# A change to a kernel

A Trainium2 kernel in raw Bass. Each change is traced through the code before it is run; then its result is given, and at the end why.

## The inputs

From the reference program:

~~~python
D_MODEL = 1024
BATCH = 1
SEQ = 1024
DEPTH = 1
CHUNK = 64
EPS = 1e-6
GDN_HEADS = 8
GDN_DK = 64
GDN_DV = 64
CONV_K = 4
GDN_QK = GDN_HEADS * GDN_DK
GDN_V = GDN_HEADS * GDN_DV
GDN_CONV_W = 2 * GDN_QK + GDN_V
FOX_HEADS = 8
FOX_DH = 64
FOX_W = FOX_HEADS * FOX_DH
Q_BLOCK = 128
N_BRANCH = 2
SPLIT_SIZES = (GDN_CONV_W, GDN_V, GDN_HEADS, GDN_HEADS,
               FOX_W, FOX_W, FOX_W, FOX_W, FOX_HEADS,
               N_BRANCH * D_MODEL)
D_IN = sum(SPLIT_SIZES)
kernel_name = "hybrid_gdn_fox_gated_merge"
_drawn_inputs = setup_inputs
def setup_inputs(seed: int = 0) -> dict:
    key = jax.random.key(seed)
    ks = jax.random.split(key, 20)
    f32 = jnp.float32
    nrm = lambda k, shape, scale: jax.random.normal(k, shape, f32) * scale
    gain = lambda k, shape: 1.0 + 0.02 * jax.random.normal(k, shape, f32)
    dt = jnp.exp(jax.random.uniform(ks[5], (DEPTH, GDN_HEADS), f32,
                                    math_log(0.001), math_log(0.1)))
    return {
        'x': jax.random.normal(ks[0], (BATCH, SEQ, D_MODEL), f32),
        'norm_w': gain(ks[1], (DEPTH, D_MODEL)),
        'w_in': nrm(ks[2], (DEPTH, D_MODEL, D_IN), D_MODEL ** -0.5),
        'gate_b': nrm(ks[3], (DEPTH, N_BRANCH * D_MODEL), 0.02),
        'conv_w': nrm(ks[4], (DEPTH, CONV_K, GDN_CONV_W), CONV_K ** -0.5),
        'a_log': jnp.log(jax.random.uniform(ks[6], (DEPTH, GDN_HEADS), f32, 1.0, 16.0)),
        'dt_bias': dt + jnp.log(-jnp.expm1(-dt)),
        'gdn_norm_w': gain(ks[7], (DEPTH, GDN_DV)),
        'f_bias': 2.0 + 0.1 * jax.random.normal(ks[8], (DEPTH, FOX_HEADS), f32),
        'fox_qn_w': gain(ks[9], (DEPTH, FOX_DH)),
        'fox_kn_w': gain(ks[10], (DEPTH, FOX_DH)),
        'fox_on_w': gain(ks[11], (DEPTH, FOX_DH)),
        'w_up_gdn': nrm(ks[12], (DEPTH, GDN_V, D_MODEL), GDN_V ** -0.5),
        'w_up_fox': nrm(ks[13], (DEPTH, FOX_W, D_MODEL), FOX_W ** -0.5),
        'w_out': nrm(ks[14], (DEPTH, D_MODEL, D_MODEL), D_MODEL ** -0.5),
        'final_norm_w': gain(ks[15], (D_MODEL,)),
    }
def setup_inputs(seed=0):
    import zlib
    import numpy as np
    out = dict(_drawn_inputs(seed))
    spreads = {}
    factors = {'norm_w': 3.235,
     'gate_b': 8.0,
     'gdn_norm_w': 8.0,
     'f_bias': 3.153,
     'fox_qn_w': 8.0,
     'fox_kn_w': 8.0,
     'fox_on_w': 8.0,
     'final_norm_w': 2.86}
    for name, (base, spread) in spreads.items():
        noise = np.random.default_rng([zlib.crc32(name.encode()), seed]).standard_normal(out[name].shape)
        drawn = base * np.exp(spread * noise) if base else spread * noise
        out[name] = __import__('jax').numpy.asarray(drawn.astype(out[name].dtype))
    for name, factor in factors.items():
        out[name] = (out[name] * factor).astype(out[name].dtype)
    return out
~~~

## The kernel

This version passes the check below. Parts that the changes do not touch are left out, as marked.

~~~python
import math
from contextlib import ExitStack
import concourse.bass as bass
from concourse import mybir
F32 = mybir.dt.float32
F32R = mybir.dt.float32r
I32 = mybir.dt.int32
ALU = mybir.AluOpType
ACT = mybir.ActivationFunctionType
ds = bass.ds
P = 128
HALF = 512
# ... lines 13 to 16 left out
C = 64
LN_SCALE = -0.5 * math.log(64.0)
def program(nc, x, norm_w, w_in, gate_b, conv_w, a_log, dt_bias, gdn_norm_w, f_bias,
# ... lines 20 to 24 left out
    PAIRS = H // 2
# ... lines 26 to 29 left out
    COL_B = COL_Z + HW
    COL_A = COL_B + H
    COL_FOX = COL_A + H
    COL_F = COL_FOX + 4 * HW
    COL_GATE = COL_F + H
    QKV_T = QKV // P
    N_GDN = QKV_T + PAIRS
    N_FOX = 4 * PAIRS
    assert S == 2 * HALF and NT == 8 and KT == 8 and PAIRS == 4 and QKV_T == 12
    w_view = w_in[0].rearrange("(k p) n -> p k n", p=P)
    up_view = [w_up_gdn[0].rearrange("(k p) n -> p k n", p=P), w_up_fox[0].rearrange("(k p) n -> p k n", p=P)]
    rows_dram = nc.dram_tensor("rows_scratch", [3, H, S], F32, kind="Internal").ap()
    y_dram = nc.dram_tensor("y_scratch", [PAIRS * P, S], F32, kind="Internal").ap()
    m_dram = nc.dram_tensor("m_scratch", [D, S], F32, kind="Internal").ap()
    fox_dram = nc.dram_tensor("fox_scratch", [(N_FOX + PAIRS) * P, S], F32, kind="Internal").ap()
    ln_dram = nc.dram_tensor("ln_scratch", [2, H, S], F32, kind="Internal").ap()
    er_dram = nc.dram_tensor("er_scratch", [H, S], F32, kind="Internal").ap()
    fr_dram = nc.dram_tensor("fr_scratch", [PAIRS, 2, 2, S], F32, kind="Internal").ap()
    kk_dram = nc.dram_tensor("kk_scratch", [P, C, C], F32, kind="Internal").ap()
    ee_dram = nc.dram_tensor("ee_scratch", [P, C, C], F32, kind="Internal").ap()
    tt_dram = nc.dram_tensor("tt_scratch", [P, C, C], F32, kind="Internal").ap()
    kk_tile = kk_dram.rearrange("(h t c) j i -> t (c j) h i", h=H, c=2)
    ee_heads = ee_dram.rearrange("(b a x) j i -> b a j x i", b=2, a=PAIRS)
    tt_chunk = tt_dram.rearrange("(b a x) j i -> b x j a i", b=2, a=PAIRS)
    ctx = ExitStack()
    with ctx:
        def sem(name):
            return ctx.enter_context(nc.semaphore(name))
        def sb(name, shape, dt=F32, where=ctx):
            return where.enter_context(nc.sbuf_tensor(name, shape, dt))
        pj = ctx.enter_context(nc.psum_tensor("pj", [P, 2, HALF], F32))
        pa = ctx.enter_context(nc.psum_tensor("pa", [P, 2, HALF], F32))
        pb = ctx.enter_context(nc.psum_tensor("pb", [P, 2, HALF], F32))
        pc = ctx.enter_context(nc.psum_tensor("pc", [P, 2, HALF], F32))
        h_hi = sb("h_hi", [P, KT, S], F32R)
        h_lo = sb("h_lo", [P, KT, S], F32R)
        w_raw = sb("w_raw", [P, 2, KT, P])
# ... lines 67 to 72 stand in the diff
        eps_t = vecs[:, 0:1]
        gdn_nw = vecs[:, 1:2]
        fox_nw = {"q": vecs[:, 2:3], "k": vecs[:, 3:4], "o": vecs[:, 4:5]}
        sgn, bias_raw, bias_s, alog_raw, coef = (vecs[:, 5 + n:6 + n] for n in range(5))
        sel = sb("sel", [P, 32])
        tmp = sb("tmp", [P, S])
        consts_loaded = sem("consts_loaded")
        w_loaded = [sem("w_loaded0"), sem("w_loaded1")]
        w_hi_done = sem("w_hi_done")
        w_ready = sem("w_ready")
        pj_done = sem("pj_done")
        pj_free = sem("pj_free")
        SMALL_DMAS = 3
        def load_w(sp, m, col, slot):
            if not (isinstance(m, int) and m < 2):
                sp.wait_ge(w_ready, m - 1)
            sp.dma_start(w_raw[:, slot], w_view[:, :, ds(col, P)]).then_inc(w_loaded[slot], 16)
        def loads_of(m2, slot):
            return 16 * (m2 + 1) + (16 * (SMALL_DMAS - 1) if slot == 0 else 0)
        def split_hi(act, m, m2, slot):
            act.wait_ge(w_loaded[slot], loads_of(m2, slot))
            if not (isinstance(m, int) and m < 2):
                act.wait_ge(pj_done, 2 * (m - 1))
            nc.scalar.activation(w_hi[:, slot], w_raw[:, slot], ACT.Copy).then_inc(w_hi_done, 1)
        def split_lo(dve, m, slot):
            dve.wait_ge(w_hi_done, m + 1)
            nc.vector.tensor_tensor(w_lo[:, slot], w_raw[:, slot], w_hi[:, slot].bitcast(F32),
                                    ALU.subtract).then_inc(w_ready, 1)
        def project(pe, n, slot, half, k, banks=2):
            if k == 0:
                if half == 0:
                    pe.wait_ge(w_ready, n + 1)
                pe.wait_ge(pj_free, 2 * n + half + 3 - banks)
            o = pj[:, half * (banks - 1)]
            cols = slice(HALF * half, HALF * half + HALF)
            nc.tensor.matmul(o, w_hi[:, slot, k], h_hi[:, k, cols], start=(k == 0), stop=False)
            nc.tensor.matmul(o, w_hi[:, slot, k], h_lo[:, k, cols], start=False, stop=False)
            last = nc.tensor.matmul(o, w_lo[:, slot, k], h_hi[:, k, cols], start=False, stop=(k == KT - 1))
            if k == KT - 1:
                last.then_inc(pj_done, 1)
        outer = ctx.enter_context(ExitStack())
        with ExitStack() as same_place:
            qkv_r = sb("qkv_r", [P, QKV_T, S], F32R, where=same_place)
        qkv = sb("qkv", [P, QKV_T, S], where=outer)
        zg = sb("zg", [P, PAIRS, S], where=outer)
        st = outer.enter_context(ExitStack())
        big = sb("big", [P, C * C], where=st)
        att = sb("att", [P, C * C], where=st)
        xc = sb("xc", [P, CONV - 1 + S], where=st)
        ebuf = sb("ebuf", [P, S], where=st)
        rows_in = sb("rows_in", [P, P], where=st)
        stat = sb("stat", [P, NT], where=st)
        mq = sb("mq", [P, 4, C], where=st)
        rr = sb("rr", [P, 3, C], where=st)
        tokq = sb("tokq", [P, 3, C], where=st)
        tok3 = sb("tok3", [P, 4, 2 * NT, PAIRS], where=st)
# ... lines 129 to 135 stand in the diff
        xt, xs, nw_bc = qkv[:, 0:NT], qkv[:, NT:NT + 4], ebuf[:, :]
        u_row, e_row, sp_row, keep_row = (big[:, S * n:S * n + S] for n in range(4))
        crow = att[:, 0:S]
        k_sq = zg[:, :, :]
        q_sq = att[:, :].rearrange("p (a s) -> p a s", a=PAIRS)
        kk_st = att[:, :].rearrange("p (a s) -> p a s", a=PAIRS)[:, 2:4]
        lnrow = tmp[:, :]
        fst = xc[:, CONV - 1:].rearrange("p (a s) -> p a s", a=2)
        tm = zg[:, :, :].rearrange("p a (j i) -> p (a j) i", i=C)
        dk = big[:, :].rearrange("p (j i) -> p j i", i=C)
        de = att[:, :].rearrange("p (j i) -> p j i", i=C)
        ktail = big[:, :].rearrange("p (x a d) -> p x a d", x=2 * NT, a=PAIRS)
        at = att[:, :].rearrange("p (x a i) -> p x a i", x=2 * NT, a=PAIRS)
        tinv = tmp[:, :].rearrange("p (n c a i) -> p n c a i", n=2, c=2, a=PAIRS)
        from_keys = mq[:, :, :]
        zeroed = sem("zeroed")
        masks = sem("masks")
        x_loaded = [sem(f"x_loaded{t}") for t in range(NT)]
        nw_loaded = sem("nw_loaded")
        rstd_step = sem("rstd_step")
        xs_done = sem("xs_done")
        x_turned = sem("x_turned")
        h_hi_done = sem("h_hi_done")
        h_done = sem("h_done")
        vec_step = sem("vec_step")
        row_act = sem("row_act")
        row_dve = sem("row_dve")
        rows_stored = sem("rows_stored")
        conv_step = sem("conv_step")
        exp_done = sem("exp_done")
        silu_step = sem("silu_step")
        sq_done = sem("sq_done")
        ssq_mm = sem("ssq_mm")
        ln_done = sem("ln_done")
        ln_stored = sem("ln_stored")
        mq_loaded = sem("mq_loaded")
        r_done = sem("r_done")
        tokq_done = sem("tokq_done")
# ... lines 174 to 230 left out
        SUBS = C - 2
# ... lines 232 to 242 left out
        def tok_cols(t):
            return slice(P * t, P * t + P)
        def half_rows(n):
            return slice(DH * n, DH * n + DH)
        def chunk_cols(x):
            return slice(C * x, C * x + C)
# ... lines 249 to 252 left out
        def o_banks(t):
            return pc if t % 2 == 0 else pa
# ... lines 255 to 258 left out
        with nc.Block() as block:
            @block.sync
            def _(sp):
# ... lines 262 to 290 left out
                def store_kk(g):
                    sp.wait_ge(kk_out, g + 1)
                    for t2 in range(2):
                        src = kk_st[:, g % 2, HALF * t2:HALF * t2 + HALF].rearrange("p (h i) -> p h i", i=C)
# ... lines 295 to 305 left out
                for n, src in enumerate((rows_dram[0], rows_dram[1], ln_dram[0])):
                    sp.dma_start(mq[:, n], src.rearrange("h (n i) -> (h n) i", i=C)).then_inc(mq_loaded, 16)
# ... lines 308 to 320 left out
                sp.dma_start(mq[:, 3], ln_dram[1].rearrange("h (n i) -> (h n) i", i=C)).then_inc(mq_loaded, 16)
# ... lines 322 to 324 left out
                sp.dma_start(er_dram.rearrange("h (n i) -> (h n) i", i=C), tokq[:, 0]).then_inc(er_stored, 16)
# ... lines 326 to 334 left out
                def load_er(t):
# ... lines 336 to 339 left out
                    for b in range(2):
                        sp.dma_start(er_slot(t)[half_rows(b)],
                                     er_dram[PAIRS * b:PAIRS * b + PAIRS, tok_cols(t)].partition_broadcast(DH)
# ... lines 343 to 383 left out
            def _(pool):
# ... lines 385 to 394 left out
                link(nc.gpsimd.memset(blk_ones[:, :], 0.0))
                link(nc.gpsimd.memset(blk_ones[0:DH, 0:DH], 1.0))
                link(nc.gpsimd.memset(blk_ones[DH:P, DH:P], 1.0))
# ... lines 398 to 400 left out
                def keep_lower(buf, made, keep):
                    for part in range(2):
                        rows = buf[:, 32 * part:32 * part + 32]
                        pool.wait_ge(made, part + 1)
                        nc.gpsimd.affine_select(rows, rows, pattern=[[-1, 32], [1, C]], base=-32 * part, channel_multiplier=0,
# ... lines 406 to 408 left out
                for t in range(NT):
                    pool.wait_ge(o_out, 3 * t + 3)
                    nc.gpsimd.tensor_tensor(vt_r[:, :, tok_cols(t)], vt[:, :, tok_cols(t)], kt_r[:, :, tok_cols(t)].bitcast(F32),
                                            ALU.subtract).then_inc(pool_part, 1)
            @block.scalar
            def _(act):
# ... lines 415 to 428 left out
                def high(t):
                    for b in range(2):
                        act.wait_ge(x_turned, 2 * t + b + 1)
                        nc.scalar.activation(h_hi[:, 4 * b:4 * b + 4, P * t:P * t + P],
                                             turn_banks[t % 2][:, b].rearrange("p (k c) -> p k c", c=P), ACT.Copy).then_inc(h_hi_done, 1)
# ... lines 434 to 440 left out
                nc.scalar.activation(w_hi[:, 0, :, 0:ROWS], w_raw[:, 0, :, 0:ROWS], ACT.Copy).then_inc(w_hi_done, 1)
# ... lines 442 to 452 left out
                def take_rows(half):
                    act.wait_ge(pj_done, 2 * half + 1)
                    nc.scalar.activation(u_row[0:ROWS, HALF * half:HALF * half + HALF], (pj, pc)[half][0:ROWS, 0], ACT.Identity,
                                         bias=bias_s[0:ROWS], scale=sgn[0:ROWS]).then_inc(pj_free, 1)
                def take_half(half, psum, count):
                    act.wait_ge(pj_done, count)
                    nc.scalar.activation(xc[:, CONV - 1 + HALF * half:CONV - 1 + HALF * half + HALF],
                                         psum, ACT.Copy).then_inc(pj_free, 1)
# ... lines 461 to 465 left out
                take_half(1, pc[:, 1], 4)
# ... lines 467 to 479 left out
                def take_spill(n, half):
# ... lines 481 to 487 left out
                    nc.scalar.activation(stage, pj[:, half], ACT.Copy).then_inc(pj_free, 1)
# ... lines 489 to 492 left out
                    act.wait_ge(conv_step, CONV * n)
                    act.wait_ge(silu_step, 2 * (n - 1))
                    nc.scalar.activation(ebuf[:, :], qkv[:, TILE_M[n]], ACT.Exp, scale=-1.0).then_inc(exp_done, 1)
                    if n < N_CONV:
                        take_half(0, pj[:, 0], 2 * n + 3)
                    else:
                        take_spill(N_Z, 0)
                    act.wait_ge(silu_step, 2 * (n - 1) + 1)
                    nc.scalar.activation(ebuf[:, :], ebuf[:, :], ACT.Ln).then_inc(exp_done, 1)
                    act.wait_ge(exp_done, 3 * (n - 1) + 2)
                    nc.scalar.activation(ebuf[:, :], ebuf[:, :], ACT.Exp, scale=-1.0).then_inc(exp_done, 1)
                def squares(n):
                    act.wait_ge(silu_step, 2 * n)
                    src, dst = (kt, k_sq) if n <= PAIRS else (qt, q_sq)
                    if n == PAIRS + 1:
                        act.wait_ge(rows_stored, 48)
                    if n == PAIRS + 3:
                        act.wait_ge(kk_stored[0], 64)
                        act.wait_ge(kk_stored[1], 64)
                    p = (n - 1) % PAIRS
                    nc.scalar.activation(dst[:, p], src[:, p], ACT.Square).then_inc(sq_done, 1)
                def log_sums(n):
                    act.wait_ge(ssq_mm, n + 1)
                    if n:
                        act.wait_ge(ln_stored, 32)
                    nc.scalar.activation(lnrow, pa[:, :, :].rearrange("p a s -> p (a s)"), ACT.Ln, bias=eps_t).then_inc(ln_done, 1)
                def take_kk(g):
                    act.wait_ge(kk_mm, g + 1)
                    if g < 2:
                        act.wait_ge(rows_stored, 48)
                    else:
                        act.wait_ge(kk_stored[g % 2], 32)
                    src = pb if g % 2 == 0 else pc
                    nc.scalar.activation(kk_st[:, g % 2].rearrange("p (t b x) -> p b t x", t=2, b=2),
                                         src[:, :, :].rearrange("p b (t x) -> p b t x", t=2), ACT.Copy).then_inc(kk_out, 1)
                def exp_wide(buf, before, done):
                    for part in range(2):
                        act.wait_ge(pool_part, before + part + 1)
# ... lines 531 to 537 stand in the diff
                        squares(n - 1)
                    if n == 2 * PAIRS + 1:
                        squares(n - 2)
                        squares(n - 1)
                    if n == 6:
                        log_sums(0)
                        take_kk(0)
                        take_kk(1)
                    if n == 7:
                        take_kk(2)
                        take_kk(3)
                    if n == 8:
                        act.wait_ge(r_done, 3)
                        nc.scalar.activation(tokq[:, 0], rr[:, 0], ACT.Exp).then_inc(tokq_done, 1)
                        nc.scalar.activation(tokq[:, 1], rr[:, 1], ACT.Exp, bias=mq[:, 0, C - 1:C], scale=-1.0).then_inc(tokq_done, 1)
                        nc.scalar.activation(tokq[:, 2], mq[:, 1], ACT.Exp).then_inc(tokq_done, 1)
                        nc.scalar.activation(glv[:, :], mq[:, 0, C - 1:C], ACT.Exp).then_inc(tokq_done, 1)
                    if n == 10:
                        log_sums(1)
                    if n == 12:
                        exp_wide(big, 0, dk_exp)
                    if n == 12:
                        act.wait_ge(r_done, 5)
                        act.wait_ge(tok_mm, 1)
                        nc.scalar.activation(tokq[:, 0], rr[:, 2], ACT.Exp).then_inc(er_exp, 1)
                    silu_act(n)
                def tile_operands(t):
                    act.wait_ge(k_turned, t + 1)
                    for x in (2 * t, 2 * t + 1):
                        for p in range(PAIRS):
                            last = nc.scalar.activation(ktail[:, x, p], pa[:, p // 2, chunk_cols(2 * (x % 2) + p % 2)], ACT.Copy,
                                                        scale=tok3[:, 1, x, p:p + 1])
                    last.then_inc(kv_scaled, 1)
                    act.wait_ge(v_turned1, t + 1)
                    for x in (2 * t, 2 * t + 1):
                        for p in range(PAIRS):
                            for b in range(2):
                                last = nc.scalar.activation(vt[half_rows(b), p, chunk_cols(x)],
                                                            pc[half_rows(0), b, chunk_cols(PAIRS * (x % 2) + p)],
                                                            ACT.Copy, scale=tok3[half_rows(0), 2 + b, x, p:p + 1])
# ... lines 578 to 599 left out
                def o_norms(t):
                    o_t, sq_t, rs_t = (buf[:, :, tok_cols(t)] for buf in (qt, vt, kt))
                    act.wait_ge(ossq_mm, t + 1)
                    nc.scalar.activation(rs_t, o_banks(t)[:, 0].rearrange("p (a c) -> p a c", c=P), ACT.Ln, bias=eps_t,
# ... lines 604 to 611 left out
                for t in range(NT):
# ... lines 613 to 623 left out
                    nc.scalar.activation(by_bank(qt[:, :, tok_cols(t)]), o_banks(t)[:, :, 0:2 * P].rearrange("p g (a c) -> p g a c", c=P),
                                         ACT.Copy).then_inc(o_out, 1)
                    act.wait_ge(o_out, 3 * t + 1)
                    nc.scalar.activation(vt[:, :, tok_cols(t)], qt[:, :, tok_cols(t)], ACT.Square).then_inc(o_out, 1)
                    act.wait_ge(o_out, 3 * t + 2)
                    nc.scalar.activation(kt_r[:, :, tok_cols(t)], vt[:, :, tok_cols(t)], ACT.Copy).then_inc(o_out, 1)
# ... lines 630 to 635 left out
            def _(dve):
# ... lines 637 to 723 left out
                def substitute(count):
                    for _ in range(count):
# ... lines 726 to 728 left out
                        w = C - 1 - j
                        part = tmp[:, 0:j * w].rearrange("p (c i) -> p c i", i=w)
                        dve.wait_ge(m_step, 2 * j - 1)
                        nc.vector.tensor_tensor(part, tm[:, j:j + 1, j + 1:C].broadcast_to([P, j, w]),
                                                tm[:, 0:j, j:j + 1].broadcast_to([P, j, w]), ALU.mult).then_inc(m_step, 1)
                        dve.wait_ge(m_step, 2 * j)
                        nc.vector.tensor_tensor(tm[:, 0:j, j + 1:C], tm[:, 0:j, j + 1:C], part, ALU.add).then_inc(m_step, 1)
                        done[0] += 1
                def spread(buf, part, left, right, done):
                    js = slice(32 * part, 32 * part + 32)
                    nc.vector.tensor_tensor(buf[:, js], left.unsqueeze(1).broadcast_to([P, 32, C]),
                                            right[:, js].unsqueeze(2).broadcast_to([P, 32, C]), ALU.subtract).then_inc(done, 1)
                for n in range(1, N_CONV + 1):
# ... lines 742 to 753 left out
                    if n == 12:
                        dve.wait_ge(tok_mm, 1)
                        nc.vector.tensor_copy(tok3[:, :, :, :].rearrange("p n x a -> p (n x a)"),
                                              pc[:, 0, 0:4 * C])
                        nc.vector.tensor_copy(gl[:, :, :].rearrange("p n a -> p (n a)"), pc[:, 1, 0:C])
# ... lines 759 to 766 left out
                def tile_scores(t):
# ... lines 768 to 770 left out
                    nc.vector.tensor_tensor(scores, pb[:, :, 0:PAIRS * C].rearrange("p g (x i) -> p g x i", x=2), scores,
                                            ALU.mult).then_inc(at_done, 1)
                def scale_q(t):
                    dve.wait_ge(er_loaded[t % 2], 32 * (t // 2) + 32)
                    dve.wait_ge(kq_mm, t + 1)
                    nc.vector.tensor_tensor(qt[:, :, tok_cols(t)], qt[:, :, tok_cols(t)], er_slot(t),
# ... lines 777 to 784 left out
                for n in range(N_Z, N_G):
# ... lines 786 to 793 left out
                    if n == KQ_AT + NT - 1:
                        assert done[0] == SUBS
                        dve.wait_ge(m_step, 2 * SUBS + 1)
                        nc.vector.memset(tm.rearrange("p j i -> p (j i)")[:, 0:C * C:C + 1], 1.0).then_inc(m_step, 1)
# ... lines 798 to 830 left out
                def o_scale(t):
                    o_t = qt[:, :, tok_cols(t)]
                    dve.wait_ge(ors_done, 2 * t + 2)
                    nc.vector.tensor_tensor(o_t, o_t, kt[:, :, tok_cols(t)], ALU.mult).then_inc(o_normed, 1)
# ... lines 835 to 862 left out
            def _(pe):
# ... lines 864 to 873 left out
                def project_half(n, half):
# ... lines 875 to 878 left out
                    o = (pj, pc)[half][used, n]
# ... lines 880 to 916 left out
                    for half in range(2):
                        for p in range(PAIRS):
                            last = nc.tensor.matmul(pa[32 * p:32 * p + 32, half], sel[:, :],
                                                    src[:, p, HALF * half:HALF * half + HALF], start=True, stop=True)
                    last.then_inc(ssq_mm, 1)
                def key_products(o, t, col):
                    for p in range(PAIRS):
                        for b in range(2):
                            for c in range(2):
                                cols = chunk_cols(2 * t + c)
                                last = nc.tensor.matmul(o[half_rows(c), b, col + C * p:col + C * p + C],
                                                        kt[half_rows(b), p, cols], kt[half_rows(b), p, cols],
                                                        start=True, stop=True)
                    return last
                def kk(g):
                    if g >= 2:
                        pe.wait_ge(kk_out, g - 1)
                    o = pb if g % 2 == 0 else pc
                    key_products(o, 2 * g, 0)
                    key_products(o, 2 * g + 1, PAIRS * C).then_inc(kk_mm, 1)
                for n in range(2, N_CONV + 1):
                    project_tile(n)
                    if n == 6:
                        head_sums(0, k_sq)
                        kk(0)
                        kk(1)
                    if n == 7:
                        kk(2)
                        kk(3)
                    if n == 11:
                        pe.wait_ge(tokq_done, 5)
                        pe.wait_ge(kk_out, 4)
                        perm = ident[:, :].rearrange("p (b a n) -> p b n a", b=2, a=PAIRS)
                        for b in range(2):
                            nc.tensor.matmul(pc[half_rows(b), 0, 0:C], tokq[:, 0], perm[:, b], start=True, stop=True)
                            nc.tensor.matmul(pc[half_rows(0), 0, chunk_cols(2 + b)], tokq[:, 2], perm[:, b],
                                             start=True, stop=True)
                            for p in range(0, PAIRS, 2):
                                nc.tensor.matmul(pc[half_rows(side(b, p)), 0, C:2 * C].rearrange("p (n a) -> p n a", a=PAIRS)[:, :, p:p + 2],
                                                 tokq[:, 1], perm[:, b, :, p:p + 2], start=True, stop=True)
                        last = nc.tensor.matmul(pc[:, 1, 0:C].rearrange("p (n a) -> p a n", a=PAIRS), blk_ones[:, :],
                                                glr[:, 0].rearrange("p (a n) -> p a n", a=PAIRS), start=True, stop=True)
                        last.then_inc(tok_mm, 1)
                    if n == 10:
                        head_sums(1, q_sq)
                for n in range(N_Z, N_G):
                    project_tile(n)
                    if KQ_AT <= n < KQ_AT + NT:
                        t = n - KQ_AT
                        pe.wait_ge(at_done, t)
                        pe.wait_ge(kv_scaled, 2 * t)
                        if t == 0:
                            pe.wait_ge(ln_done, 2)
                        for x in (2 * t, 2 * t + 1):
                            for p in (0, 2, 1, 3):
                                for b in range(2):
                                    last = nc.tensor.matmul(pb[half_rows(side(b, p)), p // 2, chunk_cols(2 * (x % 2) + p % 2)],
                                                            kt[half_rows(b), p, chunk_cols(x)], qt[half_rows(b), p, chunk_cols(x)],
                                                            start=True, stop=True)
                        last.then_inc(kq_mm, 1)
                        for x in (2 * t, 2 * t + 1):
                            for p in (0, 2, 1, 3):
                                for b in range(2):
                                    last = nc.tensor.matmul(pa[half_rows(side(b, p)), p // 2, chunk_cols(2 * (x % 2) + p % 2)],
                                                            kt[half_rows(b), p, chunk_cols(x)], ident[half_rows(b), half_rows(b)],
                                                            start=True, stop=True)
                        last.then_inc(k_turned, 1)
                        for x in (2 * t, 2 * t + 1):
                            for p in range(PAIRS):
                                for b in range(2):
                                    last = nc.tensor.transpose(pc[half_rows(0), b, chunk_cols(PAIRS * (x % 2) + p)],
                                                               vt[half_rows(b), p, chunk_cols(x)], ident[half_rows(b), half_rows(b)])
                        last.then_inc(v_turned1, 1)
                done = [0]
                def fill(count):
                    for _ in range(count):
                        tile, rest = divmod(done[0], 2 * KT)
                        project(pe, N_G + tile, (N_G + tile) % 2, rest // KT, rest % KT)
                        done[0] += 1
                def from_state(t, c):
                    x = 2 * t + c
# ... lines 998 to 1003 left out
                        if t >= 2:
                            pe.wait_ge(ors_done, 2 * t - 3)
                        pe.wait_ge(qg_done, t + 1)
                    else:
                        pe.wait_ge(au_mm, x)
                    for p in range(PAIRS):
                        for b in range(2):
                            keys = nc.tensor.matmul(pb[half_rows(b), 0, chunk_cols(p)], kt[half_rows(b), p, cols],
                                                    now[half_rows(b), p], start=True, stop=True)
                            queries = nc.tensor.matmul(o_banks(t)[half_rows(1 - b), p // 2, chunk_cols(2 * (p % 2) + c)],
                                                       now[half_rows(b), p], qt[half_rows(b), p, cols],
                                                       start=(c == 0 and p % 2 == 0), stop=False, skip_group_check=True)
                    keys.then_inc(ks_mm, 1)
                    queries.then_inc(qs_mm, 1)
                def through(t, c):
                    x = 2 * t + c
                    pe.wait_ge(tt_loaded[t % 2], 64 * (t // 2) + 64)
                    pe.wait_ge(r_step, 2 * x + 2)
                    for p in (0, 2, 1, 3):
                        for b in range(2):
                            last = nc.tensor.matmul(pb[half_rows(side(b, p)), p // 2, U_COL + DH * (p % 2):U_COL + DH * (p % 2) + DH],
                                                    tinv[half_rows(b), t % 2, c, p],
                                                    vt[half_rows(b), p, chunk_cols(x)], start=True, stop=True)
                    last.then_inc(u_mm, 1)
                def from_values(t, c):
                    x = 2 * t + c
                    cols = chunk_cols(x)
                    pe.wait_ge(u_done, x + 1)
                    pe.wait_ge(qs_mm, x + 1)
                    for p in range(PAIRS):
                        for b in range(2):
                            rows = half_rows(side(b, p))
                            states = nc.tensor.matmul(pb[half_rows(b), p // 2, S_COL + DH * (p % 2):S_COL + DH * (p % 2) + DH],
                                                      ktail[rows, x, p], vt[rows, p, cols],
                                                      start=True, stop=True)
                            outs = nc.tensor.matmul(o_banks(t)[half_rows(1 - b), p // 2, chunk_cols(2 * (p % 2) + c)], vt[rows, p, cols],
                                                    at[rows, x, p], start=False, stop=True, skip_group_check=True)
                    states.then_inc(su_mm, 1)
# ... lines 1042 to 1049 stand in the diff
                    from_state(t, 0)
                    fill(2)
                    through(t, 0)
                    fill(1)
                    if t:
                        o_sums(t - 1)
                    from_values(t, 0)
                    fill(2)
                    from_state(t, 1)
                    fill(2)
                    through(t, 1)
                    fill(2)
                    from_values(t, 1)
                    fill(2)
                o_sums(NT - 1)
                fill(KT)
                assert done[0] == 2 * (N3 - N_G) * KT + KT
        st.close()
        outer.close()
        fa = sb("fa", [P, KT, S])
        rv = sb("rv", [P, 2, S])
        with ExitStack() as late:
            ohl = sb("ohl", [P, KT, 2, D], F32R, where=late)
            fn_bc = sb("fn_bc", [P, D], where=late)
            fstat = sb("fstat", [P, 2, 3], where=late)
        st = ctx.enter_context(ExitStack())
        mst = sb("mst", [P, HALF], where=st)
        gate = sb("gate", [P, HALF], where=st)
        identr = sb("identr", [P, DH], F32R, where=st)
        maskr = sb("maskr", [P, P], F32R, where=st)
        mask_swap = sb("mask_swap", [P, P], F32R, where=st)
        mcol = sb("mcol", [P, P], where=st)
        ccol = sb("ccol", [P, H * NT], where=st)
        usq = sb("usq", [P, HALF], where=st)
        fk = sb("fk", [P, S], where=st)[:, :]
        fac = sb("fac", [P, HALF], where=st)
        lift = sb("lift", [P, HALF], F32R, where=st)
        up_hi = sb("up_hi", [P, 2, PAIRS, P], F32R, where=st)
        up_lo = sb("up_lo", [P, 2, PAIRS, P], F32R, where=st)
        ya_hi = sb("ya_hi", [P, PAIRS, S], F32R, where=st)
        ya_lo = sb("ya_lo", [P, PAIRS, S], F32R, where=st)
        up_raw = sb("up_raw", [P, PAIRS, P], where=st)
        mpart = sb("mpart", [P, 2], where=st)
        onesr = sb("onesr", [P, 1], F32R, where=st)
        ngb = sb("ngb", [P, 2 * KT], where=st)
        with ExitStack() as own:
            qk = sb("qk", [P, 4, S], F32R, where=own)
        ma = sb("ma", [P, 2, S], where=st)
        gates = sb("gates", [P, 4, HALF], where=st)
# ... lines 1099 to 1114 left out
        score_banks = ((pa[:, 0], pb[:, 0]), (pa[:, 1], pc[:, 0]))
        pv_bank = pc[:, 1]
        side_bank = pb[:, 1]
        xo = w_raw[:, :, :, :].rearrange("p a k n -> p a (k n)")
        m_hi, m_lo = h_hi, h_lo
        banks = (pj, pa, pb, pc)
        up_banks = (pa[:, 0], pa[:, 1], pb[:, 0], pb[:, 1], pc[:, 0], pc[:, 1])
# ... lines 1122 to 1162 left out
        ss_mm = sem("ss_mm")
# ... lines 1164 to 1248 left out
        with nc.Block() as block:
# ... lines 1250 to 1380 left out
            def _(act):
# ... lines 1382 to 1390 left out
                def row_norms(p):
                    act.wait_ge(fsum_mm, p + 1)
                    act.wait_ge(f_normed, 2 * p)
                    nc.scalar.activation(rbc[:, 0:HALF], side_bank, ACT.Ln, bias=eps_t, scale=1.0 / DH).then_inc(frow_act, 1)
                    act.wait_ge(frow_act, 2 * p + 1)
                    nc.scalar.activation(rbc[:, 0:HALF], rbc[:, 0:HALF], ACT.Exp, scale=-0.5).then_inc(frow_act, 1)
                def high_part(p, n):
# ... lines 1398 to 1402 left out
                    nc.scalar.activation(dst, src, ACT.Copy).then_inc(qk_hi, 1)
                def split_w_hi(tile):
# ... lines 1405 to 1407 left out
                    nc.scalar.activation(w_hi[:, slot], w_raw[:, 0], ACT.Copy).then_inc(w_hi_done, 1)
                def split_up_hi(tile):
# ... lines 1410 to 1415 left out
                    nc.scalar.activation(up_hi[:, tile % 2], up_source(tile), ACT.Copy).then_inc(up_hi_done, 1)
# ... lines 1417 to 1447 left out
                def take_out(p, h):
# ... lines 1449 to 1454 left out
                    nc.scalar.activation(u_buf[:, half_cols(h)], pv_bank, ACT.Copy).then_inc(usq_done, 1)
                    if n:
                        act.wait_ge(ss_mm, n)
                    nc.scalar.activation(usq[:, :], pv_bank, ACT.Square).then_inc(usq_done, 1)
                def sum_square(n):
# ... lines 1460 to 1462 left out
                    nc.scalar.activation(fac[:, :], side_bank, ACT.Square, scale=math.sqrt(EPS)).then_inc(den_sq, 1)
                def out_norm(n):
                    act.wait_ge(ss_mm, n + 1)
                    nc.scalar.activation(fac[:, :], side_bank, ACT.Ln, scale=1.0 / DH).then_inc(t_act, 1)
                    act.wait_ge(t_act, 2 * n + 1)
                    nc.scalar.activation(fac[:, :], fac[:, :], ACT.Exp, scale=-0.5).then_inc(t_act, 1)
                def values_out(p, h):
# ... lines 1470 to 1472 left out
                    nc.scalar.activation(v_tok[:, 4 * h:4 * h + 4], side_bank.rearrange("p (t d) -> p t d", d=P),
                                         ACT.Copy).then_inc(v_out, 1)
                def ya_high(k):
                    nc.scalar.activation(ya_hi[:, k], zg[:, k], ACT.Copy).then_inc(ya_hi_done, 1)
# ... lines 1477 to 1490 left out
                for hh in range(2):
                    nc.scalar.activation(identr[head_rows(hh), :], ident[head_rows(hh), head_rows(hh)], ACT.Copy)
                    nc.scalar.activation(mask_swap[head_rows(hh), :], mst[head_rows(1 - hh), 0:P], ACT.Copy)
                nc.scalar.activation(maskr[:, :], mst[:, 0:P], ACT.Copy).then_inc(const_made, 2)
                nc.scalar.activation(onesr[:, :], ones[:, :], ACT.Copy).then_inc(const_made, 1)
                act.wait_ge(c_turned, 1)
                nc.scalar.activation(ccol[:, 0:H * NT], side_bank[:, 0:H * NT], ACT.Copy, scale=-1.0).then_inc(const_made, 1)
# ... lines 1498 to 1557 left out
                def out_high(k):
                    act.wait_ge(wo_loaded[k % 2], 16 * (k // 2 + 1))
                    nc.scalar.activation(ohl[:, k, 0], wo_raw[:, k % 2], ACT.Copy).then_inc(o_hi_done, 1)
# ... lines 1561 to 1564 left out
                for i in range(KT + 1):
# ... lines 1566 to 1568 left out
                    if i == 0:
                        act.wait_ge(up_done, 2 * KT)
                        for k in range(PAIRS):
# ... lines 1572 to 1575 left out
                            nc.scalar.activation(yb_hi[:, k], yb_raw[k], ACT.Copy).then_inc(yb_hi_done, 1)
# ... lines 1577 to 1583 left out
                    if i in (2, 3):
                        if i == 2:
                            act.wait_ge(yb_ready, PAIRS)
                            act.wait_ge(m_stored, 16 * 2 * KT)
                            act.wait_ge(ss_mm, 2 * PAIRS)
# ... lines 1589 to 1592 left out
                for k in range(KT):
                    act.wait_ge(up2_read, 2 * k + 2)
                    nc.scalar.activation(m_hi[:, k], merged[:, k], ACT.Copy).then_inc(m_hi_done, 1)
# ... lines 1596 to 1627 left out
            def _(dve):
# ... lines 1629 to 1694 left out
                def spread_max(p, h):
# ... lines 1696 to 1702 left out
                    nc.vector.tensor_tensor(lift[:, :].rearrange("p (b c) -> p b c", c=P),
                                            side_bank[:, 0:P].unsqueeze(1).broadcast_to([P, 4, P]),
# ... lines 1705 to 1716 left out
                def add_squares(n):
                    dve.wait_ge(den_sq, n + 1)
                    dve.wait_ge(usq_done, 2 * n + 2)
                    nc.vector.tensor_tensor(usq[:, :], usq[:, :], fac[:, :], ALU.add).then_inc(u_step, 1)
# ... lines 1721 to 1875 left out
            def _(pe):
# ... lines 1877 to 1925 left out
                def head_sums(p):
# ... lines 1927 to 1930 left out
                    for n in range(4):
                        last = nc.tensor.matmul(side_bank[32 * n:32 * n + 32], sel[:, :], src[n // 2][:, half_cols(n % 2)],
# ... lines 1933 to 1957 left out
                def turn_max(p, h):
# ... lines 1959 to 1969 left out
                    nc.tensor.matmul(side_bank[:, 0:P], mcol[:, :], ident[:, :], start=True, stop=True).then_inc(rt_mm, 1)
# ... lines 1971 to 1995 left out
                                                    turn[head_rows(hh), :], identr[head_rows(hh), :], start=False,
                                                    stop=(part == 1))
                            if part:
                                last.then_inc(score_mm[hh], 1)
                def values(p, v):
                    h, j = slot(v)
                    cols = span_of(v)
                    if v == 0:
                        pe.wait_ge(v_out, 2 * p + 2)
                        if p == 0:
                            pe.wait_ge(up_free, 2)
                    if j == 0 and 2 * p + h:
                        pe.wait_ge(usq_done, 2 * (2 * p + h))
                    for hh in range(2):
                        pe.wait_ge(p_exp[hh], SLOTS * p + v + 1)
                    for hh in range(2):
                        src = weight[v % 2][hh] if j else total[h][hh]
                        last = nc.tensor.matmul(pv_bank[head_rows(hh), cols], v_tok[:, j, head_rows(hh)], src[:, cols],
                                                start=(j == 0), stop=(j == 4 * h + 3), skip_group_check=True)
                    last.then_inc(pv_mm, 1)
                def weight_sums(p, h):
                    n = 2 * p + h
                    pe.wait_ge(acc_done, adds_through(p, (3, SLOTS - 1)[h]))
                    if h:
                        pe.wait_ge(t_act, 2 * n - 1)
                    elif p + 1 < PAIRS:
                        pe.wait_ge(frow_act, 2 * (p + 1) + 1)
                    else:
                        pe.wait_ge(r_made, n + 2)
                    for hh in range(2):
                        last = nc.tensor.matmul(side_bank[head_rows(hh)], ones[:, :].broadcast_to([P, DH]), total[h][hh],
                                                start=True, stop=True)
                    last.then_inc(den_mm, 1)
                def square_sums(p, h):
                    n = 2 * p + h
                    pe.wait_ge(u_step, 2 * n + 1 + h)
                    if h == 0:
                        pe.wait_ge(den_sq, 2 * p + 1)
                    elif p + 1 < PAIRS:
                        pe.wait_ge(v_out, 2 * (p + 1) + 2)
                    nc.tensor.matmul(side_bank, blk_ones[:, :], usq[:, :], start=True, stop=True).then_inc(ss_mm, 1)
                def turn_values(p, h):
                    if h == 0:
                        pe.wait_ge(v_loaded, 16 * p + 16)
                        if p:
                            pe.wait_ge(den_sq, 2 * p)
                        else:
                            pe.wait_ge(const_made, 6)
                    else:
                        pe.wait_ge(r_made, 2 * p + 1)
                    for t in range(4):
                        last = nc.tensor.transpose(side_bank[:, P * t:P * t + P], fv[:, P * (4 * h + t):P * (4 * h + t) + P],
                                                   ident[:, :])
                    last.then_inc(v_turned, 1)
                for k in range(KT):
                    gate_product(1, k)
                    if k == KT // 2 - 1:
                        head_sums(0)
                for k in range(KT):
                    gate_product(2, k)
                pe.wait_ge(c_rows, 16)
                pe.wait_ge(frow_act, 1)
                nc.tensor.transpose(side_bank[:, 0:H * NT], mst[0:H * NT, P:2 * P], ident[0:H * NT, 0:H * NT]).then_inc(c_turned, 1)
                pe.wait_ge(ya_ready, PAIRS)
                pe.wait_ge(pj_free, 2 * N3 + 4)
                for v, bank_of in enumerate((pj[:, 1], pv_bank)):
                    for k in range(PAIRS):
                        up_product(v, k, bank_of, ya_hi, ya_lo)
                done[0] = AHEAD
                for p in range(PAIRS):
                    if p:
                        values(p - 1, SLOTS - 2)
                        values(p - 1, SLOTS - 1)
                        weight_sums(p - 1, 1)
                    max_scores(p, 0)
                    max_scores(p, 1)
                    fill(3)
                    max_scores(p, 2)
                    turn_values(p, 0)
                    max_scores(p, 3)
                    fill(5)
# ... lines 2077 to 2156 left out
        st.close()
# ... lines 2158 to 2175 left out
~~~

## The check

Each version is built for the chip and then run in the instruction-level simulator with its race detector on. The run must end, and the outputs must be finite and agree with the reference within bounds. A version can fail by a data race, a semaphore race, a deadlock, NaN or inf, wrong values, a read of memory that it has not written, or a refusal by the build. The simulator fills memory that was never written with NaN and refuses most reads of bytes that still belong to an earlier tile.

## Change 1, to the kernel above

~~~diff
--- before.py
+++ after.py
@@ -67,6 +67,8 @@
         w_hi = sb("w_hi", [P, 2, KT, P], F32R)
         w_lo = sb("w_lo", [P, 2, KT, P], F32R)
         ident = sb("ident", [P, P])
+        with ExitStack() as same_place:
+            blk_r = sb("blk_r", [P, P], F32R, where=same_place)
         blk_ones = sb("blk_ones", [P, P])
         cst = sb("cst", [P, P])
         vecs = sb("vecs", [P, 16])
@@ -129,7 +131,6 @@
         gl = sb("gl", [P, 2 * NT, PAIRS], where=st)
         glr = sb("glr", [P, 1, C], where=st)
         glv = sb("glv", [P, 1], where=st)
-        blk_o = sb("blk_o", [P, P], F32R, where=st)
         state = sb("state", [P, 3, PAIRS, DH], where=st)
         qt, kt, vt = (qkv[:, PAIRS * n:PAIRS * (n + 1)] for n in range(3))
         kt_r, vt_r = (qkv_r[:, PAIRS * n:PAIRS * (n + 1)] for n in (1, 2))
@@ -531,7 +532,7 @@
                         rows = buf[:, HALF * 4 * part:HALF * 4 * part + HALF * 4]
                         nc.scalar.activation(rows, rows, ACT.Exp).then_inc(done, 1)
                 act.wait_ge(masks, 8)
-                nc.scalar.activation(blk_o[:, :], blk_ones[:, :], ACT.Copy)
+                nc.scalar.activation(blk_r[:, :], blk_ones[:, :], ACT.Copy)
                 for n in range(1, N_CONV + 1):
                     take_qkv(n)
                     if 2 <= n <= PAIRS + 3:
@@ -1042,8 +1043,8 @@
                     outs.then_inc(au_mm, 1)
                 def o_sums(t):
                     pe.wait_ge(pool_part, 4 + t + 1)
-                    nc.tensor.matmul(o_banks(t)[:, 0], blk_o[:, :], kt_r[:, :, tok_cols(t)], start=True, stop=False)
-                    nc.tensor.matmul(o_banks(t)[:, 0], blk_o[:, :], vt_r[:, :, tok_cols(t)], start=False,
+                    nc.tensor.matmul(o_banks(t)[:, 0], blk_r[:, :], kt_r[:, :, tok_cols(t)], start=True, stop=False)
+                    nc.tensor.matmul(o_banks(t)[:, 0], blk_r[:, :], vt_r[:, :, tok_cols(t)], start=False,
                                      stop=True).then_inc(ossq_mm, 1)
                 for t in range(NT):
                     fill(1)
~~~

### Trace

1. The diff, hunk by hunk.
- Hunk 1: adds `blk_r` [128,128] F32R in a scope `same_place` that closes at once, just before `blk_ones` [128,128] F32.
- Hunk 2: removes the separate tensor `blk_o` from `st`.
- Hunk 3: the ScalarE Copy of `blk_ones` now writes `blk_r`.
- Hunk 4: both matmuls of `o_sums` take `blk_r` as stationary operand. Banks `o_banks(t)[:, 0]`, semaphores `pool_part` and `ossq_mm` are untouched.

2. Addresses. `blk_r` takes 128 × 4 = 512 bytes per partition and is freed on leaving the `with`. The next allocation, `blk_ones`, has the same size. The name `same_place` and the pair `qkv_r`/`qkv` show the aim: `kt_r` is written by ScalarE and read back over the bytes of `qkv`. So `blk_r` and `blk_ones` cover the same 512 bytes, and the Copy in hunk 3 becomes an in-place write of `blk_ones`. Before the change it only read `blk_ones`. SBUF use falls by 512 bytes.

3. Legality. The Copy reads F32 in SBUF and writes F32R in SBUF, with identical start, step and count on both sides. In `o_sums` the stationary operand is F32R, `kt_r` and `vt_r` are F32R, and the output is [128,512] fp32, one bank. Dtypes and shapes equal those of `blk_o`; only the address differs.

4. Values. The memsets write 0.0, then 1.0 in `[0:DH, 0:DH]` and `[DH:P, DH:P]`. Both values are exact under rounding to F32R, so the bytes after the Copy hold the same matrix. The Copy writes all of `blk_r` under that name before `o_sums` reads it, provided the order of step 6 holds.

5. Memsets against the Copy. The Copy follows `act.wait_ge(masks, 8)`. The old Copy read the same full `blk_ones` after this wait, so the wait already has to cover all three memsets; write after write is covered by the same wait. The body of `link` is left out.

6. Copy against `o_sums`. The Copy has no `then_inc`. For t = 0, `o_sums(0)` is issued in trip t = 1 and waits `pool_part >= 5`. GpSimd gives that count after `pool.wait_ge(o_out, 3)`, and `o_out` is raised by three ScalarE activations issued far later than the Copy. For t = 3 the waits are `pool_part >= 8`, `o_out >= 12`; for t = 7, `pool_part >= 12`, `o_out >= 24`. The Trainium skill, PSUM — Partial Sum Buffer, gives the ScalarE queue as strict FIFO and says engine-attached increments fire on completion. Between the Copy and `o_out` ScalarE also waits on its own results, as in `act.wait_ge(exp_done, 3 * (n - 1) + 2)`. That chain is the one `blk_o` relied on, and it orders the read.

7. The new hazard: who reads `blk_ones` and is not ordered with the in-place write? First printed reader: the TensorE matmul at `n == 11`, stationary `blk_ones[:, :]`, after `pe.wait_ge(tokq_done, 5)` and `pe.wait_ge(kk_out, 4)`. `kk_out` reaches 4 at `take_kk(3)`, ScalarE trip n = 7. Before it, in trips 1 to 6, `silu_act` runs; at n = 1 it waits `exp_done >= 2`, a wait on ScalarE's own activations issued after the Copy. So the Copy is complete before `kk_out` reaches 4, and the `n == 11` matmul reads after it.

8. Second printed reader: `square_sums` in the second `nc.Block()`, `matmul(side_bank, blk_ones[:, :], usq[:, :])`. It follows all `o_sums` on TensorE and waits on `u_step`, behind ScalarE's `usq_done`. It comes long after the Copy.

9. Name ownership. After the Copy the bytes were last written as `blk_r`, then read as `blk_ones` at `n == 11`, as `blk_r` in `o_sums`, and as `blk_ones` in `square_sums`. Is this a refused read of another tensor's bytes? The printed code mixes names on the `qkv` pair: `kt_r` is written in the `o_out` loop, `o_norms` then writes `kt`, GpSimd writes `vt_r` in place over `vt`. Those reads mostly follow a write under the same name, so they do not fully settle it. In raw Bass there are no pool tiles, and the bytes are written and valid; the Trainium skill does not say how an F32 matmul operand last written through an F32R alias is treated. This stays a residual risk.

10. Early readers. A reader of `blk_ones` before or beside the Copy, for example one building another constant on GpSimd or VectorE, would now race with the write unless a wait of ScalarE covers it. Lines 385 to 394, 398 to 400, 415 to 428, 434 to 440, 442 to 452 and 637 to 723 are left out; no printed line shows such a reader.

11. Neighbours on ScalarE. The instruction before is ahead of the `masks` wait; the next, in `silu_act(1)`, touch `xc`, `ebuf` and `qkv`, not these bytes. Hunk 2 removes no wait.

12. Weighing. The printed lines give no certain fault: values unchanged, write ordered after the memsets by `masks >= 8`, every printed read ordered after it. Possible faults, in order: a race with an unprinted early reader, then a refusal over the mixed names. The riskiest new access is the in-place write against the `n == 11` read of `blk_ones`, closed by `pe.wait_ge(kk_out, 4)`. The forecast is a pass.

Verdict before the run: it passes the check (chance of passing: 62 in 100).

### Result

The version read memory that it had not written, or went out of bounds.

~~~text
RuntimeError: Attempt to read data for sbuf tensor blk_ones (id: 13) accessed memory that's potentially conflicting with
  - blk_r (line 59, 
~~~

## Trying a fix

The message says a read through `blk_ones` (id 13) met bytes that count as belonging to `blk_r`; line 59 is the `return` of helper `sb`, where `blk_r` was allocated. The text is cut, so the reader is not named. Hunk 1 gives both tensors the same 512 bytes, and hunk 3 makes the Copy write them as `blk_r`. Two printed reads come later under the old name: the matmul at `n == 11`, after `kk_out` reaches 4, likely the one that stopped the run, and `square_sums` in the second block. Step 9 left exactly this open. Printed late reads of `kt_r` as F32 use `kt_r[...].bitcast(F32)`, not `kt`. The repair tried here gives both late readers the owning tensor at F32. Memsets and the Copy's source precede the change of owner and keep `blk_ones`.

~~~diff
--- before.py
+++ after.py
@@ -956,5 +956,5 @@
                                 nc.tensor.matmul(pc[half_rows(side(b, p)), 0, C:2 * C].rearrange("p (n a) -> p n a", a=PAIRS)[:, :, p:p + 2],
                                                  tokq[:, 1], perm[:, b, :, p:p + 2], start=True, stop=True)
-                        last = nc.tensor.matmul(pc[:, 1, 0:C].rearrange("p (n a) -> p a n", a=PAIRS), blk_ones[:, :],
+                        last = nc.tensor.matmul(pc[:, 1, 0:C].rearrange("p (n a) -> p a n", a=PAIRS), blk_r[:, :].bitcast(F32),
                                                 glr[:, 0].rearrange("p (a n) -> p a n", a=PAIRS), start=True, stop=True)
                         last.then_inc(tok_mm, 1)
@@ -2035,5 +2035,5 @@
                     elif p + 1 < PAIRS:
                         pe.wait_ge(v_out, 2 * (p + 1) + 2)
-                    nc.tensor.matmul(side_bank, blk_ones[:, :], usq[:, :], start=True, stop=True).then_inc(ss_mm, 1)
+                    nc.tensor.matmul(side_bank, blk_r[:, :].bitcast(F32), usq[:, :], start=True, stop=True).then_inc(ss_mm, 1)
                 def turn_values(p, h):
                     if h == 0:
~~~

Both late matmuls now name the tensor that last wrote the bytes, while dtype, shape and the exact values 0.0 and 1.0 stay the same. The waits on `kk_out` and `u_step` already place them after the Copy, and neither space nor counts change. What remains is a reader of `blk_ones` in a left-out line, which could be refused in the same way or race with the Copy. A pass is likely. Chance of passing: 84 in 100.

The patched version passed the check.

The run confirms that reading the bytes under the name that last wrote them satisfies the check; the patched version was not run on a chip. Addresses, order, waits and values are those of the failing version, so the patch only quiets the check. It gives up nothing of the change. Neither hunk was run alone, so the need for the `square_sums` edit is not proven. No other printed matmul reads `blk_ones`.

## Why change 1 failed

The rule comes from the message and the check's description: the simulator refuses most reads under one name of bytes last written under another. Before the change the Copy wrote the separate `blk_o`, so `blk_ones` kept its bytes for both matmuls. The code shows ordered reads of the right addresses, holding 0.0 and 1.0, so in the printed lines only the checker objects.

The trace in hindsight. Step 9 reached the fault and let it go: it argued "In raw Bass there are no pool tiles, and the bytes are written and valid" and called the matter "a residual risk". It took the refusal to apply only to pool tiles, although the check states it for this raw Bass kernel. The printed code obeys it: GpSimd reads `kt_r[:, :, tok_cols(t)].bitcast(F32)` after ScalarE wrote `kt_r`, although `kt` names the same bytes as F32. Step 9 saw that such reads mostly follow a same-name write and drew from it only that "they do not fully settle it". Step 12 then said "no certain fault" and ranked an unprinted race above a refusal that holds on every schedule: the wait `kk_out >= 4` of step 7 is what guarantees that the read comes after the foreign write. The counts in steps 2, 6 and 7 hold.

To carry over. When a change aliases two SBUF tensors on the same bytes and writes through the new name, list every later read under the old name: the simulator refuses most of those that have no write of their bytes under the old name between the write through the new name and themselves, even when order and values are right. The earlier memsets of `blk_ones` did not help, because the Copy through `blk_r` came after them.
